# A change to a kernel

A Trainium2 kernel in raw Bass. Each change is traced through the code before it is run; then its result is given, and at the end why.

## The inputs

From the reference program:

~~~python
D_MODEL = 1024
BATCH = 1
SEQ = 1024
DEPTH = 1
SSM_GROUP = 16
SSM_GROUPS = 32
SSM_WIDTH = SSM_GROUP * SSM_GROUPS
SSM_STATE = 64
HEAD_DIM = 64
HEADS_PER_GROUP = 8
ATTN_PATTERNS = ((128, 1), (512, 4), (2048, 16))
N_ATTN_GROUPS = 3
ATTN_WIDTH = HEADS_PER_GROUP * HEAD_DIM
QKV_WIDTH = N_ATTN_GROUPS * ATTN_WIDTH
QBLK = 128
IN_WIDTH = SSM_WIDTH + 3 * QKV_WIDTH + 2 * D_MODEL
SPLIT_POINTS = (SSM_WIDTH, SSM_WIDTH + QKV_WIDTH, SSM_WIDTH + 2 * QKV_WIDTH,
                SSM_WIDTH + 3 * QKV_WIDTH, SSM_WIDTH + 3 * QKV_WIDTH + D_MODEL)
N_EXPERTS = 64
TOP_K = 8
N_EXPERT_GROUPS = 8
TOPK_GROUPS = 4
EXPERT_HIDDEN = 256
SHARED_HIDDEN = 256
ROUTED_SCALE = 2.5
DISPATCH_BLK = 128
LN_EPS = 1e-5
DEEPNORM_ALPHA = (2 * DEPTH) ** 0.25
DEEPNORM_BETA = (8 * DEPTH) ** -0.25
kernel_name = "s5_dilated_attn_gated_moe_deepnorm"
~~~

The reference program's inputs, by name, type and shape:

~~~text
x: float32 [1, 1024, 1024]
w_in: float32 [1, 1024, 7168]
b_in: float32 [1, 7168]
ssm_lam_re: float32 [1, 32, 64]
ssm_lam_im: float32 [1, 32, 64]
ssm_log_dt: float32 [1, 32]
ssm_b_re: float32 [1, 32, 64, 16]
ssm_b_im: float32 [1, 32, 64, 16]
ssm_c_re: float32 [1, 32, 16, 64]
ssm_c_im: float32 [1, 32, 16, 64]
ssm_d: float32 [1, 32, 16]
w_glu: float32 [1, 512, 512]
w_br_ssm: float32 [1, 512, 1024]
w_br_attn: float32 [1, 512, 1024]
w_out: float32 [1, 1024, 1024]
ln1_g: float32 [1, 1024]
ln1_b: float32 [1, 1024]
router_w: float32 [1, 1024, 64]
router_bias: float32 [1, 64]
exp_w_gate: float32 [1, 64, 1024, 256]
exp_w_up: float32 [1, 64, 1024, 256]
exp_w_down: float32 [1, 64, 256, 1024]
sh_w_gate: float32 [1, 1024, 256]
sh_w_up: float32 [1, 1024, 256]
sh_w_down: float32 [1, 256, 1024]
ln2_g: float32 [1, 1024]
ln2_b: float32 [1, 1024]
~~~

## The kernel

This version passes the check below. Parts that the changes do not touch are left out, as marked.

~~~python
from contextlib import ExitStack
import numpy as np
import concourse.bass as bass
from concourse import mybir
F32 = mybir.dt.float32
F32R = mybir.dt.float32r
BF16 = mybir.dt.bfloat16
FP16 = mybir.dt.float16
I32 = mybir.dt.int32
ALU = mybir.AluOpType
ACT = mybir.ActivationFunctionType
AX = mybir.AxisListType
P = 128
D = 1024
L = 1024
KD = D // P
NT = L // P
SSM_W, SSM_C, SSM_G, SSM_N = 512, 16, 32, 64
# ... lines 19 to 22 left out
NG, NH, DH = 3, 8, 64
HP = NH // 2
QKV = NG * NH * DH
IN_W = SSM_W + 3 * QKV + 2 * D
C_Q, C_K, C_V, C_GS, C_GA = SSM_W, SSM_W + QKV, SSM_W + 2 * QKV, SSM_W + 3 * QKV, SSM_W + 3 * QKV + D
NB_COL = IN_W // P
# ... lines 29 to 37 stand in the diff
ROUND = 1.5 * 2.0 ** 23
ALPHA = 2.0 ** 0.25
LN_EPS = 1e-5
LO = 2.0 ** -3
class Chain:
    def __init__(self, eng, sem):
        self.eng, self.sem, self.base, self.n = eng, sem, 0, 0
# ... lines 45 to 47 left out
    def sync(self):
        self.eng.wait_ge(self.sem, self.base + self.n)
    def do(self, ins):
        self(ins)
        self.sync()
    def loop(self, i, per_turn):
        self.before, self.n, self.per_turn = self.base + self.n, 0, per_turn
        self.base = self.before + i * per_turn
    def next_loop(self):
        assert self.n == self.per_turn, (self.n, self.per_turn)
        self.base, self.n = self.before, 0
    def end_loop(self, turns):
        assert self.n == self.per_turn, (self.n, self.per_turn)
        self.base, self.n = self.before + turns * self.per_turn, 0
# ... lines 62 to 65 left out
class Memory:
# ... lines 67 to 74 left out
    def sb(self, name, shape, dt=F32):
        return self.stack.enter_context(self.nc.sbuf_tensor(name, shape, dt))
    def ps(self, name, shape, dt=F32):
        return self.stack.enter_context(self.nc.psum_tensor(name, shape, dt))
    def sem(self, name):
        self.owner.sems.append(self.nc.alloc_semaphore(name))
        return self.owner.sems[-1]
def constants(nc, m):
    c = {}
    c["ident"] = m.sb("ident", [P, P])
# ... lines 85 to 89 left out
    def write_ident(pool):
        ident = c["ident"][:, :]
        pool.memset(ident, 0.0).then_inc(c["ident_zero"], 1)
        pool.wait_ge(c["ident_zero"], 1)
        pool.affine_select(out=ident, in_=ident, compare_op=ALU.not_equal, fill=1.0, base=0,
                           pattern=[[-1, P]], channel_multiplier=1).then_inc(c["ident_ready"], 1)
    def write_masks(pool):
        ch = Chain(pool, chain_sem)
        band, pair = (c[n][:, :] for n in ("mask_band", "mask_pair"))
        ch(pool.memset(band, 0.0))
        odd, near = parity[:, 0, :], parity[:, 1, :]
        ch(pool.iota(odd, pattern=[[-1, P]], base=0, channel_multiplier=1, allow_small_or_imprecise_dtypes=True))
# ... lines 102 to 107 left out
        ch(pool.affine_select(out=band, in_=band, compare_op=ALU.is_ge, fill=-NEG, base=0,
                              pattern=[[1, 2 * P]], channel_multiplier=-1))
        ch(pool.affine_select(out=pair, in_=pair, compare_op=ALU.is_ge, fill=-NEG, base=0,
                              pattern=[[-1, P]], channel_multiplier=1))
        ch.sync()
        ch(pool.affine_select(out=band, in_=band, compare_op=ALU.is_ge, fill=-NEG, base=P,
                              pattern=[[-1, 2 * P]], channel_multiplier=1))
# ... lines 115 to 155 left out
    ch.do(dve.tensor_tensor(ph, t["raw"][:, 1, :], dt, ALU.mult))
# ... lines 157 to 159 left out
        ch.do(stt(out=ph, in0=n, scalar=-part, in1=ph, op0=ALU.mult, op1=ALU.add))
# ... lines 161 to 164 left out
        ch(stt(out=sn, in0=sn, scalar=SIN[j], in1=sq, op0=ALU.add, op1=ALU.mult))
        ch.do(stt(out=cs, in0=cs, scalar=COS[j], in1=sq, op0=ALU.add, op1=ALU.mult))
    ch.do(stt(out=sn, in0=sn, scalar=SIN[6], in1=ph, op0=ALU.add, op1=ALU.mult))
    ch(stt(out=cs, in0=cs, scalar=COS[6], in1=sn, op0=ALU.add, op1=ALU.mult))
# ... lines 169 to 191 left out
        self.raw = m.sb("w_raw_first", [P, 2048])
# ... lines 193 to 195 left out
        self.qk_raw, self.both = by_k(self.raw[:, 0:1024]), self.raw[:, 1024:2048].rearrange("p (a b) -> p a b", a=4)
# ... lines 197 to 215 left out
        act.activation(self.q_hi, self.qk_raw, ACT.Copy, scale=-LO).then_inc(self.hi_made, 1)
# ... lines 217 to 220 left out
def mixer_input(nc, m, cst, io, xT_hi, xT_lo, keep, scr, first):
    with ExitStack() as stack:
# ... lines 223 to 263 left out
        staged, turned, copied_u, copied_w = m.sem("s5_staged"), m.sem("s5_turned"), m.sem("s5_ut"), m.sem("s5_wt")
# ... lines 265 to 268 left out
        ident = cst["ident"]
# ... lines 270 to 560 left out
class LateBuffers:
    def __init__(self, nc):
# ... lines 563 to 583 left out
        raw = [self.at(nc, 63872, "glu_raw", [P, 3, SSM_W]), self.at(nc, 94592, "glu_raw_last", [P, 1, SSM_W])]
# ... lines 585 to 602 left out
        self.raw, self.w_hi, self.w_lo = flat(late.raw[0]), flat(late.hi[0][:, :, :]), flat(late.lo[0][:, :, :])
# ... lines 604 to 630 left out
def attention(nc, m, cst, io, xT_hi, xT_lo, keep, scr, first, late, merged, opening, out_first):
    with ExitStack() as stack:
# ... lines 633 to 649 left out
        both = first.both
# ... lines 651 to 679 left out
        ident = cst["ident"]
# ... lines 681 to 695 left out
        def block_cols(g, blk, before=False):
# ... lines 697 to 770 left out
        def sp_store(sp, g, hp, half):
            cols = slice(2 * ROW * hp, 2 * ROW * hp + 2 * ROW)
# ... lines 773 to 897 left out
        def pe_units(pe, g):
# ... lines 899 to 913 left out
            more = g + 1 < NG
# ... lines 915 to 1127 left out
        NAMES = ("gs", "ga", "bs", "ba")
        KS, BANK = (KD, KD, 4, 4), (6, 4, 2, 0)
        raw, hi, lo, sig, bias = late.raw, late.hi, late.lo, late.sig, late.bias
        (y_hi, y_lo), (ya_hi, ya_lo) = late.y2, late.ya
        rhs = ((xT_hi, xT_lo), (xT_hi, xT_lo), late.y2, late.ya)
        ld_m, hi_made, lo_made, done = ([a.sem(f"m_{n}_{what}") for n in NAMES] for what in ("ld", "hi", "lo", "done"))
# ... lines 1134 to 1142 left out
        bank = lambda b: ps_all[:, b, :]
# ... lines 1144 to 1256 left out
        def pe_tail(pe):
# ... lines 1258 to 1268 left out
            for n in range(8):
                if n >= 2:
                    pe.wait_ge(z_sig, n - 1)
                c, cols = n % 4, half(n // 4)
# ... lines 1273 to 1370 left out
        def dve_products(dve, j, more, last=False):
            whole = merged[:, bass.ds(j, 1), :].rearrange("p o t -> p (o t)")
            slots = lambda h: bank(h).rearrange("p (s t) -> p s t", s=4)
# ... lines 1374 to 1428 left out
        with nc.Block() as block:
# ... lines 1430 to 1518 left out
            def _(pool):
# ... lines 1520 to 1529 left out
                with pool.Fori(2, NCH + 1) as k:
# ... lines 1531 to 1533 left out
                    col = lambda j, lo, hi: scan_prod[:, j, lo:hi].unsqueeze(2)
# ... lines 1535 to 1545 left out
                with pool.Fori(1, KD) as j:
                    pool.wait_ge(sig_made[0], 2 * j)
                    pool.wait_ge(sig_made[1], 2 * j)
                    pool.tensor_copy(late.bias[:, :].unsqueeze(2), gate_bias[:, :, bass.ds(j, 1)]).then_inc(gate_bias_ready, 1)
def by_row(t):
# ... lines 1551 to 1556 stand in the diff
        self.pos_m = flat[:, 4096:4608].rearrange("p (s e) -> p s e", s=NT)
        self.gates = flat[:, 4608:5376].bitcast(BF16).rearrange("p (s e c) -> p s e c", s=NT, e=NE)
        self.item_base = flat[:, 5376:5376 + ITEMS]
        self.item_e, self.loops = m.sb("item_e", [1, ITEMS], I32), m.sb("loops", [1, len(WIDTHS)], I32)
# ... lines 1561 to 1589 stand in the diff
        ch(pool.memset(info[:, :, 2], 1.0))
# ... lines 1591 to 1602 stand in the diff
        pool.wait_ge(sem, value)
        pool.sem_inc(self.pool_held, 1)
    def gather(self, pool, n, j, width):
        self.hold(pool, self.idx_made, n + 1)
        rows = min(width, P)
# ... lines 1608 to 1617 stand in the diff
                                 self.item_base[:, bass.ds(n, 1)].broadcast_to((P, NT)), ALU.subtract))
        dve.tensor_copy(self.info[:, :, 3:6], self.gates[:, :, bass.ds(e, 1), :].rearrange("p s o c -> p s (o c)"))
# ... lines 1620 to 1641 stand in the diff
        chi.do(tt(number, number, self.times[:, :], ALU.mult))
        tt(self.idx[j][:, :], known, number, ALU.add).then_inc(self.idx_made, 1)
def project_and_route(nc, m, cst, io, merged, it, scr, out_first):
    with ExitStack() as stack:
# ... lines 1646 to 1654 left out
        rows = lambda s: x_in[slot_of[s]]
# ... lines 1656 to 1666 left out
        raw = [whole(sh_raw), whole(w_raw)]
# ... lines 1668 to 1677 left out
        score, sel, key, gates = (table(n) for n in range(4))
# ... lines 1679 to 1688 left out
        onesf, trif = a.sb("rt_onesf", [NE, P]), a.sb("rt_trif", [NE, NE])
        slot_n, ecol = a.sb("rt_slot", [P, P]), a.sb("rt_ecol", [NE, P])
        cnt = a.sb("rt_cnt", [NE, 4])
        NX = (L - 1) // CAP
        over, big, place = a.sb("rt_over", [NE, NX]), a.sb("rt_big", [NE, NX]), a.sb("rt_place", [NE, NX])
# ... lines 1694 to 1706 stand in the diff
                 "logits_done", "logits_copied", "r_done", "score", "mask", "pos_done", "cnt_done", "over", "place_done",
                 "place_ready", "tab_done", "tab_ready", "gates", "pieces", "gu_done", "silu", "h", "h_hi", "h_lo", "dn_done", "acc",
                 "rt_patterns", "dve_ch", "pool_ch", "dve_idx")
        (done, read, eps_ready, summed, centred, squared, root, ready,
         ld_rows, turned, x_hi_made, x_lo_made, ld_r, ld_b, ld_d, r_hi_made, r_lo_made, sh_hi_made, sh_lo_made,
# ... lines 1712 to 1719 left out
        it.shares = acc_ready
        ident = cst["ident"]
# ... lines 1722 to 1728 left out
        def routing_sync(sp):
            def load_x(s):
                sp.dma_start(rows(s), x_d[:, s, :]).then_inc(ld_x[slot_of[s]], 16)
            for j in range(KD):
# ... lines 1733 to 1736 left out
                if j == 3:
                    sp.dma_start(r_raw[:, :, :], by_k("router_w")).then_inc(ld_r, 16)
                    sp.dma_start(bias[:, :], io["router_bias"].broadcast_to((P, NE))).then_inc(ld_b, 16)
                    sp.dma_start(raw[0], by_k("sh_w_gate")).then_inc(ld_sh[0], 16)
                    for t, src in ((gain, io["ln1_g"]), (shift, io["ln1_b"])):
                        sp.dma_start(t[:, :], src.broadcast_to((P, D))).then_inc(ld_rows, 16)
# ... lines 1743 to 1748 left out
            for s in range(NT):
# ... lines 1750 to 1753 left out
                if s == 3:
                    sp.dma_start(raw[1], by_k("sh_w_up")).then_inc(ld_sh[1], 16)
# ... lines 1756 to 1778 left out
        def routing_pool(pool):
# ... lines 1780 to 1786 left out
            ch(pool.iota(piece_n[:, :], pattern=[[1, NX]], base=1, channel_multiplier=0, allow_small_or_imprecise_dtypes=True))
            ch(pool.memset(at_most[:, 0:1], 1.0))
            ch(pool.memset(at_most[:, NC:NC + 1], 0.0))
            ch(pool.memset(it.item_e[:, :], 0))
# ... lines 1791 to 1797 stand in the diff
                                     pattern=[[1, P]], channel_multiplier=-1))
            ch.do(pool.affine_select(out=trif[:, :], in_=trif[:, :], compare_op=ALU.is_gt, fill=0.0, base=0,
                                     pattern=[[1, NE]], channel_multiplier=-1))
# ... lines 1801 to 1804 left out
            rest = (gates, left, left)
# ... lines 1806 to 1815 left out
        def routing_tensor(pe, read_end):
            ends = []
            def product(s, j):
                pair = s if s < 4 else s % 2
# ... lines 1820 to 1828 left out
                if j == KD - 1:
                    ins.then_inc(done, 1)
            def turn_rows(n):
# ... lines 1832 to 1840 left out
                ins.then_inc(turned, 1)
            def logits(half):
# ... lines 1843 to 1846 left out
                cols = slice(512 * half, 512 * half + 512)
# ... lines 1848 to 1851 left out
            def gate_up(n, which=(0, 1)):
                c, cols = n // 2, slice(512 * (n % 2), 512 * (n % 2) + 512)
# ... lines 1854 to 1914 left out
            pe.matmul(ps_cnt[0:NE, 8:8 + NC + 2], trif[:, :], kind[:, :], start=True, stop=True)
            pe.matmul(ps_cnt[:, 20:20 + NC + 2], onesf[:, :], kind[:, :], start=True, stop=True).then_inc(place_done, 1)
            gate_up(3)
            pe.wait_ge(place_ready, 1)
# ... lines 1919 to 1925 stand in the diff
            pe.wait_ge(sh_lo_made, 3)
            for s in range(NT):
# ... lines 1928 to 1931 left out
        def routing_scalar(act):
            for j in range(1, KD):
                if j == KD - 1:
                    act.wait_ge(out_first.last_row, 1)
                act.activation(tiles_of(act_hi[:, j, :]), tokens_of(merged[:, j, :]), ACT.Copy).then_inc(mh, 1)
# ... lines 1937 to 1939 left out
                if j == 4:
                    act.activation(w_hi[:, 0, :], out_first.w_hi, ACT.Copy).then_inc(out_first.hi_home, 1)
# ... lines 1942 to 1945 left out
                act.activation(w_hi[:, j, :], w_raw[:, j % 2, :], ACT.Copy).then_inc(wh, 1)
            act.wait_ge(ld_r, 16)
            act.activation(r_hi[:, :, :], r_raw[:, :, :], ACT.Copy).then_inc(r_hi_made, 1)
            act.wait_ge(eps_ready, 1)
            def statistics(s):
# ... lines 1951 to 1953 left out
                act.activation(junk[:, :], rows(s), ACT.Copy, accum_out=cell(s, SUM)).then_inc(summed, 1)
                act.wait_ge(summed, s + 1)
                act.activation(cell(s, NEG_MEAN), cell(s, SUM), ACT.Copy, scale=-1.0 / D).then_inc(centred, 1)
# ... lines 1957 to 1959 left out
                act.activation(cell(s, ROOT), cell(s, SQUARES), ACT.Sqrt, bias=cell(0, EPS), scale=1.0 / D).then_inc(root, 1)
            def rows_hi(s):
                for n in (2 * s, 2 * s + 1):
                    act.wait_ge(turned, n + 1)
                    if n == 0:
                        act.wait_ge(done, 4)
                    act.activation(act_hi[:, 4 * (n % 2):4 * (n % 2) + 4, P * s:P * s + P],
                                   ps_t[:, n % 2, :].rearrange("p (k t) -> p k t", k=4), ACT.Copy).then_inc(x_hi_made, 1)
            def split_hi(w, out, src, sem):
                act.wait_ge(sem, 16)
                act.activation(out, src, ACT.Copy).then_inc(sh_hi_made, 1)
# ... lines 1971 to 1987 left out
            act.activation(logits_T[:, 0:512], ps_l[0:NE, 0, :], ACT.Copy).then_inc(logits_copied, 1)
# ... lines 1989 to 1991 left out
            act.activation(logits_T[:, 512:1024], ps_l[0:NE, 1, :], ACT.Copy).then_inc(logits_copied, 1)
# ... lines 1993 to 1996 left out
            for n in range(4):
# ... lines 1998 to 2004 left out
                act.activation(h_hi[:, n // 2, 512 * (n % 2):512 * (n % 2) + 512], h[:, :], ACT.Copy).then_inc(h_hi_made, 1)
        def routing_vector(dve):
            ch, chi = Chain(dve, dve_sem), Chain(dve, dve_idx_sem)
# ... lines 2008 to 2019 left out
            def residual(s):
                dve.wait_ge(ld_x[slot_of[s]], 16 * (1 + slot_of[:s].count(slot_of[s])))
                dve.wait_ge(done, s + 1)
                pair = s if s < 4 else s % 2
                dve.scalar_tensor_tensor(out=rows(s), in0=rows(s), scalar=ALPHA, in1=ps[:, pair].rearrange("p h n -> p (h n)"),
                                         op0=ALU.mult, op1=ALU.add).then_inc(read, 1)
            def normal(s):
# ... lines 2027 to 2033 left out
                if s >= 4:
                    dve.wait_ge(stored[s % 4], 16)
                    dve.wait_ge(turned, 2 * (s - 4) + 2)
# ... lines 2037 to 2073 left out
            def share(n):
# ... lines 2075 to 2080 left out
                cols = slice(512 * (n % 2), 512 * (n % 2) + 512)
# ... lines 2082 to 2118 left out
            tt(gates, gates, tot[:, 1, :].unsqueeze(2).broadcast_to(W), ALU.mult).then_inc(gates_ready, 1)
# ... lines 2120 to 2180 left out
            def add_share(s):
                dve.wait_ge(dn_done, s + 1)
                if s < 2:
                    dve.wait_ge(turned, 2 * NT)
# ... lines 2185 to 2205 left out
def load_weights(sp, io, it, n, j, which):
    e = sp.value_load(it.item_e[0:1, bass.ds(n, 1)], min_val=0, max_val=NE - 1)
    src = [io["exp_w_gate"][0].rearrange("e (q k) n -> q e (k n)", k=KD), io["exp_w_up"][0].rearrange("e (q k) n -> q e (k n)", k=KD)]
    for w in range(2):
        if w in which:
            sp.dma_start(it.raw[j][w].unsqueeze(1), src[w][:, bass.ds(e, 1), :]).then_inc(it.ld[j][w], 16)
    if 2 in which:
        sp.dma_start(it.raw[j][2].unsqueeze(1), io["exp_w_down"][0].rearrange("e (p c) n -> p e (c n)", c=2)[:, bass.ds(e, 1), :]).then_inc(it.ld[j][2], 16)
def experts(nc, m, cst, io, scr, it, ln2, merged, out, routing):
    with ExitStack() as stack:
        a = Memory(nc, stack, m)
        QD = D // 4
        GATE, UP, DOWN = range(3)
        routing_sync, routing_tensor, routing_scalar, routing_vector, routing_pool = routing
        raw, x_main, x_rest, idx, gate_new, ld, gathered = it.raw, it.x_main, it.x_rest, it.idx, it.gate_new, it.ld, it.gathered
        hi = [a.sb(f"w_hi_{j}", [P, 2048], F32R) for j in range(2)]
        lo = [a.sb(f"w_lo_{j}", [P, 2048], F32R) for j in range(2)]
        xT = a.sb("xe", [P, KD, CAP])
# ... lines 2224 to 2242 stand in the diff
               io["exp_w_up"][0].rearrange("e (q k) n -> q e (k n)", k=KD),
               io["exp_w_down"][0].rearrange("e (p c) n -> p e (c n)", c=2)]
        by_quarter = lambda t: t.rearrange("t (q c) -> (t q) c", q=4)
        acc_rows = (scr["acc"], by_quarter(scr["acc"]))
        w3 = lambda t: t.rearrange("p (k n) -> p k n", k=KD)
        d3 = lambda t: t.rearrange("p (c n) -> p c n", c=2)
# ... lines 2249 to 2264 stand in the diff
                routing_sync(sp)
                def load(n, j, width):
                    e = sp.value_load(it.item_e[0:1, bass.ds(n, 1)], min_val=0, max_val=NE - 1)
                    free = [sp.snap(v) for v in (4 * (n - 2) + 2, 4 * (n - 2) + 4, 2 * (n - 2) + 2)]
                    rest_free = sp.snap(n - 1)
                    for w in (GATE, UP, DOWN) if width > P else (DOWN, GATE, UP):
                        if w < DOWN:
                            sp.wait_ge(gu_done, free[w])
                        if w == DOWN:
                            if width > P:
                                sp.wait_ge(rest_done, rest_free)
                            sp.wait_ge(lo_made, free[w])
                        sp.dma_start(raw[j][w].unsqueeze(1), src[w][:, bass.ds(e, 1), :]).then_inc(ld[j][w], 16)
                kinds, rest_pairs, pairs = classes(sp)
                for width, first, end in kinds:
                    with sp.Fori(first, end) as i:
                        for j in range(2):
                            load(2 * (i + 1) + j, j, width)
# ... lines 2283 to 2290 stand in the diff
            @block.gpsimd
            def _(pool):
                routing_pool(pool)
                def hold(sem, value):
                    it.hold(pool, sem, value)
                def turn(n, j, width, ahead2, pair, rests):
                    rows = min(width, P)
                    if ahead2:
                        hold(turned, 2 * n + 2)
                        if width > P:
# ... lines 2301 to 2314 stand in the diff
                                            compute_op=ALU.add).then_inc(scattered[j], 16)
                for s in range(4):
                    hold(it.acc_out[s], 32)
                kinds, rest_pairs, pairs = classes(pool)
                for width, first, end in kinds:
                    with pool.Fori(first, end) as i:
                        for j in range(2):
                            turn(2 * i + j, j, width, True, i, rest_pairs)
                turn(2 * pairs, 0, WIDTHS[-1], False, pairs, rest_pairs)
# ... lines 2324 to 2330 stand in the diff
                def turn_rows(j, uses, width):
                    rows = min(width, P)
                    pe.wait_ge(gathered[j], 16 * uses)
                    for b in range(2):
# ... lines 2335 to 2350 stand in the diff
                    pe.wait_ge(h_ready, 2 * n)
                    for w in (GATE, UP):
                        pe.wait_ge(ld[j][w], 16 * (pair + 1))
# ... lines 2354 to 2358 left out
                    if ahead1:
                        pe.wait_ge(silu_made, 2 * n + 2)
                        pe.wait_ge(it.idx_made, n + 3 if ahead2 else n + 2)
                        turn_rows(1 - j, pair + 1 + j, width)
                    pe.wait_ge(y_evac, 2 * n)
                    if width > P:
# ... lines 2365 to 2374 stand in the diff
                        cols = slice(512 * half, 512 * half + 512)
                        for c in range(2):
                            if half == 0:
                                pe.wait_ge(h_made, 2 * n + c + 1)
                            ins = mm3(pe, ps_y[0:rows, half, :], h_hi[:, c, 0:rows], h_lo[:, c, 0:rows],
                                      d3(hi[j][:, :])[:, c, cols], d3(lo[j][:, :])[:, c, cols], c == 0, c == 1)
                        ins.then_inc(y_done, 1)
                pe.wait_ge(it.shares, NT - 1)
                pe.wait_ge(it.idx_made, 2)
                turn_rows(0, 1, CAP)
                pe.wait_ge(it.shares, NT)
                for width, first, end in kinds:
                    with pe.Fori(first, end) as i:
                        for j in range(2):
                            turn(2 * i + j, j, width, True, True, i, rest_pairs)
                turn(2 * pairs, 0, WIDTHS[-1], True, False, pairs, rest_pairs)
                turn(2 * pairs + 1, 1, WIDTHS[-1], False, False, pairs, rest_pairs)
            @block.scalar
            def _(act):
                routing_scalar(act)
                def split_hi(j, uses):
                    act.wait_ge(ld[j][DOWN], 16 * uses)
                    for piece in range(2):
                        act.activation(piece_of(hi[j], piece), piece_of(raw[j][DOWN], piece), ACT.Copy).then_inc(hi_made, 1)
                def rows_in(n, width):
                    act.wait_ge(turned, 2 * n + 1)
                    out, in_ = rows_piece(0, min(width, P))
# ... lines 2402 to 2409 stand in the diff
                        act.wait_ge(gu_done, 4 * n + c + 1)
                        act.activation(silu[:, c, 0:width], ps_gu[:, 2 * GATE + c, 0:width], ACT.Silu).then_inc(silu_made, 1)
                    if ahead1:
                        act.wait_ge(y_done, 2 * n)
                        split_hi(1 - j, pair + 1 + j)
                        rows_in(n + 1, width)
# ... lines 2416 to 2424 stand in the diff
                                       scale=gate[j][0:rows, 0:1]).then_inc(y_evac, 1)
                act.wait_ge(turned, 2)
                for b, made in enumerate((x_by_act, x_by_dve)):
# ... lines 2428 to 2435 stand in the diff
                    with act.Fori(first, end) as i:
                        for j in range(2):
                            turn(2 * i + j, j, width, True, i, rest_pairs)
                turn(2 * pairs, 0, WIDTHS[-1], True, pairs, rest_pairs)
# ... lines 2440 to 2442 left out
            def _(dve):
                routing_vector(dve)
                tt = dve.tensor_tensor
                chi = Chain(dve, dve_idx_sem)
# ... lines 2447 to 2451 left out
                def rows_in(n, width):
                    dve.wait_ge(turned, 2 * n + 2)
                    out, in_ = rows_piece(1, min(width, P))
# ... lines 2455 to 2464 stand in the diff
                def hidden(n, c, width):
                    rows = min(width, P)
                    dve.wait_ge(gu_done, 4 * n + c + 3)
                    dve.wait_ge(silu_made, 2 * n + c + 1)
                    tt(h[:, c, 0:width], silu[:, c, 0:width], ps_gu[:, 2 * UP + c, 0:width], ALU.mult).then_inc(h_ready, 1)
# ... lines 2470 to 2486 left out
                kinds, rest_pairs, pairs = classes(dve)
# ... lines 2488 to 2498 left out
class OutputNorm:
    def __init__(self, m, merged, junk, scr, ln2, out):
        self.rows, self.junk, self.ln2 = merged, junk, ln2
# ... lines 2502 to 2518 left out
    def statistics(self, act):
        part, rows, junk = self.part, self.rows, self.junk
        act.wait_ge(self.eps_ready, 1)
        def total(s):
# ... lines 2523 to 2525 left out
            act.activation(junk, rows[:, s, :], ACT.Copy, accum_out=part(s, self.SUM)).then_inc(self.summed, 1)
        def centre(s):
            act.wait_ge(self.summed, s)
            act.activation(part(s, self.NEG_MEAN), part(s, self.SUM), ACT.Copy, scale=-1.0 / D).then_inc(self.centred, 1)
# ... lines 2530 to 2532 left out
        def root_of(s):
            if s:
                act.wait_ge(self.squared, s)
                act.activation(part(s, self.ROOT), part(s, self.SQUARES), ACT.Sqrt, bias=part(0, self.EPS), scale=1.0 / D).then_inc(self.root, 1)
# ... lines 2537 to 2547 left out
        part, rows, ln2 = self.part, self.rows, self.ln2
        ch = Chain(dve, self.dve_sem)
# ... lines 2550 to 2591 left out
        it = ItemRows(m, merged, scr, early_act)
# ... lines 2593 to 2595 left out
def kernel(**inputs):
# ... lines 2597 to 2620 left out
    scr = {"c_op": nc.dram_tensor("scr_c_op", (P, 2 * PAIRS, 2 * P), F32).ap(),
# ... lines 2622 to 2626 left out
           "acc": nc.dram_tensor("scr_acc", (L, D), F32).ap()}
# ... lines 2628 to 2630 left out
~~~

## The check

Each version is built for the chip and then run in the instruction-level simulator with its race detector on. The run must end, and the outputs must be finite and agree with the reference within bounds. A version can fail by a data race, a semaphore race, a deadlock, NaN or inf, wrong values, a read of memory that it has not written, or a refusal by the build. The simulator fills memory that was never written with NaN and refuses most reads of bytes that still belong to an earlier tile.

## Change 1, to the kernel above

~~~diff
--- before.py
+++ after.py
@@ -29,9 +29,11 @@
 ROW = DH + 2
 NE, EH = 64, 256
 TOPK = 8
-CAP = 160
-REST = CAP - P
-WIDTHS = (CAP, 152, 144, 136, P, 112, 96)
+CAP = 192
+REST = 32
+SETS = (CAP - P) // REST
+ONE_SET = P + REST
+WIDTHS = (CAP, ONE_SET, 152, 144, 136, P, 112, 96)
 EMPTY = 2048.0
 ITEMS = 192
 NEG = -1.0e30
@@ -1551,6 +1553,10 @@
     return t.rearrange("p (q k) -> p q k", k=KD)
 def by_chunk(t):
     return t.rearrange("p (k q) -> p q k", k=KD)
+def sets_of(width):
+    return -(-max(width - P, 0) // REST)
+def set_rows(r, width):
+    return slice(P + REST * r, min(P + REST * r + REST, width))
 class ItemRows:
     def __init__(self, m, merged, scr, act):
         flat = merged[:, :, :].rearrange("p a b -> p (a b)")
@@ -1561,29 +1567,34 @@
         self.act = act
         self.raw = [[m.sb(f"w_raw_{j}{w}", [P, 2048])[:, :] for w in range(3)] for j in range(2)]
         self.x_main = [m.sb(f"x_main_{j}", [P, D])[:, :] for j in range(2)]
-        self.x_rest = [m.sb(f"x_rest_{j}", [P, D // 4])[:, :] for j in range(2)]
+        self.x_rest = [[m.sb(f"x_rest_{j}", [P, D // 4])[:, :]] for j in range(2)]
         self.sel = m.sb("e_sel", [P, NT, 2 * P], BF16)
         m.sb("act_end", [P, 512])
-        self.gate_new = [m.sb(f"gate_new_{j}", [P, 2]) for j in range(2)]
-        self.idx = [m.sb(f"idx_{j}", [P, 2], I32) for j in range(2)]
+        self.gate_new = [m.sb(f"gate_new_{j}", [P, 1 + SETS]) for j in range(2)]
+        self.idx = [m.sb(f"idx_{j}", [P, 1 + SETS], I32) for j in range(2)]
         self.slots = m.sb("e_slots", [P, 2 * P], BF16)
         self.place = m.sb("e_place", [P, NT])
         self.info = m.sb("e_info", [P, NT, 6], BF16)
-        self.dummy, self.neg_slot, self.times = m.sb("e_dummy", [P, 2]), m.sb("e_neg_slot", [P, 2]), m.sb("e_times", [P, 2])
-        self.idx_f = m.sb("e_idx_f", [P, 2, 2])
+        self.dummy, self.neg_slot, self.times = (m.sb("e_" + n, [P, 1 + SETS]) for n in ("dummy", "neg_slot", "times"))
+        self.idx_f = m.sb("e_idx_f", [P, 2, 1 + SETS])
         self.ld = [[m.sem(f"ld_e{j}{w}") for w in range(3)] for j in range(2)]
         self.gathered = [m.sem("gathered_0"), m.sem("gathered_1")]
-        self.rest_gathered = [m.sem("rest_gathered_0"), m.sem("rest_gathered_1")]
+        self.rest_gathered = [[m.sem(f"rest_gathered_{j}{r}") for r in range(SETS)] for j in range(2)]
         self.acc_out = [m.sem(f"acc_out{j}") for j in range(4)]
         self.patterns, self.sel_ready, self.sums_done, self.idx_made, self.pool_held = (
             m.sem("it_" + n) for n in ("patterns", "sel", "sums", "idx", "pool_held"))
         quarter = lambda t: t.rearrange("t (q c) -> (t q) c", q=4)
         self.x_rows = (scr["x1"], quarter(scr["x1"]))
+    def second_set(self, m):
+        more = m.sb("x_rest_more", [P, 2, D // 4])
+        for j in range(2):
+            self.x_rest[j].append(more[:, j, :])
+        self.sel_more, self.slots_more = m.sb("e_sel_more", [P, NT, P], BF16), m.sb("e_slots_more", [P, P], BF16)
     def write_patterns(self, pool, ch):
-        rest = slice(1, 2)
         slots, info, dummy, neg_slot, times = self.slots, self.info, self.dummy, self.neg_slot, self.times
         exact = {"allow_small_or_imprecise_dtypes": True}
-        ch(pool.iota(slots[:, P:2 * P], pattern=[[0, 4], [1, REST]], base=P, channel_multiplier=0, **exact))
+        for r, quarters in enumerate((slots[:, P:2 * P], self.slots_more[:, :])):
+            ch(pool.iota(quarters, pattern=[[0, 4], [1, REST]], base=P + REST * r, channel_multiplier=0, **exact))
         ch(pool.iota(slots[:, 0:P], pattern=[[1, P]], base=0, channel_multiplier=0, **exact))
         ch(pool.iota(info[:, :, 0], pattern=[[0, NT]], base=-L, channel_multiplier=NT, **exact))
         ch(pool.iota(info[:, :, 1], pattern=[[1, NT]], base=0, channel_multiplier=0, **exact))
@@ -1591,12 +1602,12 @@
         ch(pool.iota(dummy[:, 0:1], pattern=[[0, 1]], base=L, channel_multiplier=1, **exact))
         ch(pool.iota(neg_slot[:, 0:1], pattern=[[0, 1]], base=0, channel_multiplier=-1, **exact))
         ch(pool.memset(times[:, 0:1], 1.0))
-        ch(pool.memset(times[:, 1:2], 4.0))
+        ch(pool.memset(times[:, 1:1 + SETS], 4.0))
         ch.sync()
         for q in range(4):
             rows = slice(REST * q, REST * q + REST)
-            ch.do(pool.iota(dummy[rows, rest], pattern=[[0, 1]], base=4 * (L + P) + q, channel_multiplier=4, **exact))
-            ch.do(pool.iota(neg_slot[rows, rest], pattern=[[0, 1]], base=-4 * P, channel_multiplier=-4, **exact))
+            ch.do(pool.iota(dummy[rows, 1:1 + SETS], pattern=[[4 * REST, SETS]], base=4 * (L + P) + q, channel_multiplier=4, **exact))
+            ch.do(pool.iota(neg_slot[rows, 1:1 + SETS], pattern=[[-4 * REST, SETS]], base=-4 * P, channel_multiplier=-4, **exact))
         ch.sync()
         pool.sem_inc(self.patterns, 1)
     def hold(self, pool, sem, value):
@@ -1608,10 +1619,10 @@
         pool.indirect_dma_start(out=self.x_main[j][0:rows, :], out_offset=None, in_=self.x_rows[0],
                                 in_offset=bass.IndirectOffsetOnAxis(ap=self.idx[j][0:rows, 0:1], axis=0),
                                 bounds_check=L - 1, oob_is_err=False).then_inc(self.gathered[j], 16)
-        if width > P:
-            pool.indirect_dma_start(out=self.x_rest[j], out_offset=None, in_=self.x_rows[1],
-                                    in_offset=bass.IndirectOffsetOnAxis(ap=self.idx[j][:, 1:2], axis=0),
-                                    bounds_check=4 * L - 1, oob_is_err=False).then_inc(self.rest_gathered[j], 16)
+        for r in range(sets_of(width)):
+            pool.indirect_dma_start(out=self.x_rest[j][r], out_offset=None, in_=self.x_rows[1],
+                                    in_offset=bass.IndirectOffsetOnAxis(ap=self.idx[j][:, 1 + r:2 + r], axis=0),
+                                    bounds_check=4 * L - 1, oob_is_err=False).then_inc(self.rest_gathered[j][r], 16)
     def select(self, dve, chi, n, width):
         e = dve.value_load(self.item_e[0:1, bass.ds(n, 1)], min_val=0, max_val=NE - 1)
         chi.do(dve.tensor_tensor(self.place[:, :], self.pos_m[:, :, bass.ds(e, 1)].rearrange("p s o -> p (s o)"),
@@ -1620,22 +1631,26 @@
         for s in range(NT):
             slots = 2 * P if width > P else P
             ins = dve.tensor_scalar(self.sel[:, s, 0:slots], self.slots[:, 0:slots], self.place[:, s:s + 1], None, ALU.is_equal)
+            if width > ONE_SET:
+                ins = dve.tensor_scalar(self.sel_more[:, s, :], self.slots_more[:, :], self.place[:, s:s + 1], None, ALU.is_equal)
         ins.then_inc(self.sel_ready, 1)
     def sums(self, pe, ps, n, width):
         pe.wait_ge(self.sel_ready, n + 1)
         pe.wait_ge(self.idx_made, n)
         for s in range(NT):
             ins = pe.matmul(ps[:, 0:6], self.sel[:, s, 0:P], self.info[:, s, :], start=(s == 0), stop=(s == NT - 1))
-        for s in range(NT if width > P else 0):
-            ins = pe.matmul(ps[:, 8:14], self.sel[:, s, P:2 * P], self.info[:, s, :], start=(s == 0), stop=(s == NT - 1))
+        for r in range(sets_of(width)):
+            for s in range(NT):
+                ins = pe.matmul(ps[:, 8 + 8 * r:14 + 8 * r], (self.sel_more[:, s, :] if r else self.sel[:, s, P:2 * P]), self.info[:, s, :],
+                                start=(s == 0), stop=(s == NT - 1))
         ins.then_inc(self.sums_done, 1)
     def indices(self, dve, chi, ps, n, j):
         dve.wait_ge(self.sums_done, n + 1)
         tt = dve.tensor_tensor
-        col = lambda i: ps[:, i:i + 9:8]
+        col = lambda i: ps[:, i:i + 8 * SETS + 1:8]
         known, number = self.idx_f[:, 0, :], self.idx_f[:, 1, :]
         chi(tt(known, col(2), self.neg_slot[:, :], ALU.mult))
-        chi(dve.tensor_reduce(self.gate_new[j][:, :], ps[:, 0:16].rearrange("p (c i) -> p c i", c=2)[:, :, 3:6], AX.X, ALU.add))
+        chi(dve.tensor_reduce(self.gate_new[j][:, :], ps[:, 0:8 + 8 * SETS].rearrange("p (c i) -> p c i", i=8)[:, :, 3:6], AX.X, ALU.add))
         chi.do(dve.tensor_copy(number, col(0)))
         chi(tt(known, known, self.dummy[:, :], ALU.add))
         chi.do(tt(number, number, col(1), ALU.add))
@@ -1694,13 +1709,15 @@
         NC = len(WIDTHS)
         at_most, kind, where, piece_n = a.sb("rt_at_most", [NE, NC + 1]), a.sb("rt_kind", [NE, NC + 2]), a.sb("rt_where", [NE, NC + 3]), a.sb("rt_piece", [NE, NX])
         onehot = w_raw[0:NE, 0, 0:(NX + 1) * P].rearrange("p (j n) -> p j n", j=NX + 1)
-        base_w = a.sb("rt_base_w", [NE, NX + 1, P])
+        base_c = a.sb("rt_base", [NE, NX + 1])
+        base_w = [base_c[:, j:j + 1].broadcast_to((NE, P)) for j in range(NX + 1)]
         sizes, upto, pairs = (a.sb("rt_" + n, [P, NC]) for n in ("sizes", "upto", "pairs"))
+        it.second_set(a)
         ps = a.ps("ps_wo", [P, 4, 2, 512])
         ps_t, ps_l = ps[:, 2], ps[:, 3]
         ps_s = ps[:, 0:2].rearrange("p a b c -> p (a b) c")
         ps_r = ps_t[:, 0, :].rearrange("p (s e) -> p s e", s=NT)
-        ps_pos, ps_cnt, ps_tab, ps_it = ps_l[:, 1, :], ps_l[:, 0, 0:32], ps_t[:, 1, :], ps_t[:, 0, 0:16]
+        ps_pos, ps_cnt, ps_tab, ps_it = ps_l[:, 1, :], ps_l[:, 0, 0:32], ps_t[:, 1, :], ps_t[:, 0, 0:8 + 8 * SETS]
         mh, ml, wh, wl, ld_w = out_first.mh, out_first.ml, out_first.wh, out_first.wl, out_first.ld_w
         names = ("done", "read", "eps", "summed", "centred", "squared", "root", "ready",
                  "ld_rows", "turned", "x_hi", "x_lo", "ld_r", "ld_b", "ld_d", "r_hi", "r_lo", "sh_hi", "sh_lo",
@@ -1791,7 +1808,7 @@
             ch(pool.iota(ecol[:, :], pattern=[[0, P]], base=0, channel_multiplier=1, allow_small_or_imprecise_dtypes=True))
             ch.sync()
             for j in range(NX + 1):
-                ch.do(pool.memset(base_w[:, j, :], float(CAP * j - EMPTY)))
+                ch.do(pool.memset(base_c[:, j:j + 1], float(CAP * j - EMPTY)))
             ch.do(pool.affine_select(out=low8[:, :, :], in_=low8[:, :, :], compare_op=ALU.is_gt, fill=0.0, base=0,
                                      pattern=[[1, 8], [-1, 8]], channel_multiplier=0))
             ch.do(pool.affine_select(out=tri[:, :], in_=tri[:, :], compare_op=ALU.is_gt, fill=0.0, base=0,
@@ -1919,7 +1936,7 @@
             for n, w in ((0, None), (1, base_w)):
                 cols = slice(P * n, P * n + P)
                 for j in range(NX + 1):
-                    ins = pe.matmul(ps_tab[:, cols], ecol[:, :] if w is None else base_w[:, j, :], onehot[:, j, :],
+                    ins = pe.matmul(ps_tab[:, cols], ecol[:, :] if w is None else base_w[j], onehot[:, j, :],
                                     start=(j == 0), stop=(j == NX))
             ins.then_inc(tab_done, 1)
             pe.wait_ge(h_lo_made, 4)
@@ -2224,19 +2241,19 @@
         silu, h = a.sb("e_silu", [P, 2, CAP]), a.sb("e_h", [P, 2, CAP])
         h_hi, h_lo = a.sb("e_h_hi", [P, 2, P], F32R), a.sb("e_h_lo", [P, 2, P], F32R)
         y_main = [a.sb(f"y_main_{j}", [P, D]) for j in range(2)]
-        y_rest = [a.sb(f"y_rest_{j}", [P, QD]) for j in range(2)]
-        gate = [a.sb(f"gate_{j}", [P, 2]) for j in range(2)]
-        out_idx = [a.sb(f"out_idx_{j}", [P, 2], I32) for j in range(2)]
+        y_rest = [[a.sb(f"y_rest_{j}{r}", [P, QD]) for r in range(SETS)] for j in range(2)]
+        gate = [a.sb(f"gate_{j}", [P, 1 + SETS]) for j in range(2)]
+        out_idx = [a.sb(f"out_idx_{j}", [P, 1 + SETS], I32) for j in range(2)]
         ps_gu = a.ps("ps_gu", [P, 4, 512])
         ps_t = a.ps("ps_xt", [P, 512])
         ps_y = a.ps("ps_ye", [P, 3, 512])
-        ps_it = ps_t[:, 2 * P:2 * P + 16]
+        ps_it = ps_gu[:, 3, 256:264 + 8 * SETS]
         (hi_made, lo_made, gu_done, silu_made, h_ready, h_hi_made, h_made, turned, x_by_act, x_by_dve, y_done, y_evac, idx_kept, dve_idx_sem) = (
             a.sem("ex_" + n) for n in
             ("hi", "lo", "gu", "silu", "h", "h_hi", "h_lo", "turned", "x_act", "x_dve", "y_done", "y_evac", "idx_kept", "dve_idx"))
         rest_done, rest_evac, rest_turned, rest_by_act = (a.sem("ex_rest_" + n) for n in ("done", "evac", "turned", "by_act"))
         scattered = [a.sem("scattered_0"), a.sem("scattered_1")]
-        rest_out = [a.sem("rest_out_0"), a.sem("rest_out_1")]
+        rest_out = [[a.sem(f"rest_out_{j}{r}") for r in range(SETS)] for j in range(2)]
         norm = OutputNorm(a, merged, x_main[0], scr, ln2, out)
         ident = cst["ident"]
         src = [io["exp_w_gate"][0].rearrange("e (q k) n -> q e (k n)", k=KD),
@@ -2249,16 +2266,18 @@
         piece_of = lambda t, piece: t[:, 1024 * piece:1024 * piece + 1024]
         def rows_piece(b, rows):
             return xT[:, 4 * b:4 * b + 4, 0:rows], ps_gu[:, b, :].rearrange("p (k t) -> p k t", k=4)[:, :, 0:rows]
-        def rest_piece(width):
-            return (xT[:, :, P:width].rearrange("p (q c) t -> p c q t", c=2),
-                    ps_t[:, 0:2 * P].rearrange("p (c q t) -> p c q t", c=2, q=4)[:, :, :, 0:width - P])
+        def rest_piece(r, width):
+            rows = set_rows(r, width)
+            return (xT[:, :, rows].rearrange("p (q c) t -> p c q t", c=2),
+                    ps_t[:, 2 * P * r:2 * P * r + 2 * P].rearrange("p (c q t) -> p c q t", c=2, q=4)[:, :, :, 0:rows.stop - rows.start])
         RESTS = [width for width in WIDTHS if width > P]
         def classes(eng):
             return by_class([read_end(eng, n) for n in range(len(WIDTHS))])
         def read_end(eng, n):
             return eng.value_load(it.loops[0:1, n:n + 1], min_val=n + 1, max_val=70)
         def by_class(end):
-            return [(width, end[n - 1] if n else 0, end[n]) for n, width in enumerate(WIDTHS)], end[len(RESTS) - 1], end[-1]
+            return ([(width, end[n - 1] if n else 0, end[n]) for n, width in enumerate(WIDTHS)],
+                    (end[len(RESTS) - 1], end[0]), end[-1])
         with nc.Block() as block:
             @block.sync
             def _(sp):
@@ -2283,8 +2302,6 @@
                 for name, row in (("gain", io["ln2_g"]), ("shift", io["ln2_b"])):
                     sp.dma_start(ln2[name][:, :], row.broadcast_to((P, D))).then_inc(ln2["loaded"], 16)
                 for j in range(2):
-                    sp.wait_ge(rest_out[j], 16 * rest_pairs)
-                for j in range(2):
                     sp.wait_ge(scattered[j], 16 * (pairs + 1))
                 norm.load(sp)
                 norm.store(sp)
@@ -2301,14 +2318,18 @@
                             hold(rest_turned, n + 1)
                         it.gather(pool, n + 2, j, width)
                     hold(scattered[1 - j], 16 * (pair + j))
+                    for r in range(sets_of(width)):
+                        hold(rest_out[1 - j][r], 16 * (pair + j))
+                    if width == ONE_SET and j == 0:
+                        hold(rest_out[1][1], 16 * rests[1])
                     if width > P:
-                        hold(rest_out[1 - j], 16 * (pair + j))
                         hold(rest_evac, n + 1)
-                        pool.indirect_dma_start(out=acc_rows[1], out_offset=bass.IndirectOffsetOnAxis(ap=out_idx[j][:, 1:2], axis=0),
-                                                in_=y_rest[j][:, :], in_offset=None, bounds_check=4 * L - 1, oob_is_err=False,
-                                                compute_op=ALU.add).then_inc(rest_out[j], 16)
+                    for r in range(sets_of(width)):
+                        pool.indirect_dma_start(out=acc_rows[1], out_offset=bass.IndirectOffsetOnAxis(ap=out_idx[j][:, 1 + r:2 + r], axis=0),
+                                                in_=y_rest[j][r][:, :], in_offset=None, bounds_check=4 * L - 1, oob_is_err=False,
+                                                compute_op=ALU.add).then_inc(rest_out[j][r], 16)
                     if width == P and j == 0:
-                        hold(rest_out[1], 16 * rests)
+                        hold(rest_out[1][0], 16 * rests[0])
                     hold(y_evac, 2 * n + 2)
                     pool.indirect_dma_start(out=acc_rows[0], out_offset=bass.IndirectOffsetOnAxis(ap=out_idx[j][0:rows, 0:1], axis=0),
                                             in_=y_main[j][0:rows, :], in_offset=None, bounds_check=L - 1, oob_is_err=False,
@@ -2324,7 +2345,8 @@
                 turn(2 * pairs + 1, 1, WIDTHS[-1], False, pairs, rest_pairs)
                 for j in range(2):
                     pool.wait_ge(scattered[j], 16 * (pairs + 1))
-                    pool.wait_ge(rest_out[j], 16 * rest_pairs)
+                    for r in range(SETS):
+                        pool.wait_ge(rest_out[j][r], 16 * rest_pairs[r])
             @block.tensor
             def _(pe):
                 kinds, rest_pairs, pairs = by_class(routing_tensor(pe, read_end))
@@ -2335,16 +2357,17 @@
                         for k in range(4):
                             ins = pe.transpose(ps_gu[:, b, P * k:P * k + rows], x_main[j][0:rows, 512 * b + P * k:512 * b + P * k + P], ident[0:rows, 0:rows])
                         ins.then_inc(turned, 1)
+                    for r in range(sets_of(width)):
+                        pe.wait_ge(it.rest_gathered[j][r], 16 * uses)
+                        for c in range(2):
+                            ins = pe.transpose(ps_t[:, 2 * P * r + P * c:2 * P * r + P * c + P], x_rest[j][r][:, P * c:P * c + P], ident[:, :])
                     if width > P:
-                        pe.wait_ge(it.rest_gathered[j], 16 * uses)
-                        for c in range(2):
-                            ins = pe.transpose(ps_t[:, P * c:P * c + P], x_rest[j][:, P * c:P * c + P], ident[:, :])
                         ins.then_inc(rest_turned, 1)
                 def turn(n, j, width, ahead1, ahead2, pair, rests):
                     rows = min(width, P)
                     pe.wait_ge(x_by_act, n + 1)
                     if width >= P:
-                        pe.wait_ge(rest_by_act, n + 1 if width > P else 2 * rests + 1)
+                        pe.wait_ge(rest_by_act, n + 1 if width > P else 2 * rests[0] + 1)
                     if ahead2:
                         it.sums(pe, ps_it, n + 2, width)
                     pe.wait_ge(x_by_dve, n + 1)
@@ -2365,10 +2388,12 @@
                         pe.wait_ge(h_ready, 2 * n + 2)
                         pe.wait_ge(ld[j][DOWN], 16 * (pair + 1))
                         pe.wait_ge(rest_evac, n)
-                        for c in range(2):
-                            for q in range(4):
-                                ins = pe.matmul(ps_y[REST * q:REST * q + width - P, 2, 0:QD], h[:, c, P:width],
-                                                d3(raw[j][DOWN])[:, c, QD * q:QD * q + QD], start=(c == 0), stop=(c == 1))
+                        for r in range(sets_of(width)):
+                            rows_r = set_rows(r, width)
+                            for c in range(2):
+                                for q in range(4):
+                                    ins = pe.matmul(ps_y[REST * q:REST * q + rows_r.stop - rows_r.start, 2, QD * r:QD * r + QD], h[:, c, rows_r],
+                                                    d3(raw[j][DOWN])[:, c, QD * q:QD * q + QD], start=(c == 0), stop=(c == 1))
                         ins.then_inc(rest_done, 1)
                     pe.wait_ge(lo_made, 2 * n + 2)
                     for half in range(2):
@@ -2402,8 +2427,10 @@
                     act.activation(out, in_, ACT.Copy).then_inc(x_by_act, 1)
                     if width > P:
                         act.wait_ge(rest_turned, n + 1)
-                        out, in_ = rest_piece(width)
-                        act.activation(out, in_, ACT.Copy).then_inc(rest_by_act, 1)
+                        for r in range(sets_of(width)):
+                            out, in_ = rest_piece(r, width)
+                            ins = act.activation(out, in_, ACT.Copy)
+                        ins.then_inc(rest_by_act, 1)
                 def turn(n, j, width, ahead1, pair, rests):
                     rows = min(width, P)
                     for c in range(2):
@@ -2416,9 +2443,12 @@
                     act.wait_ge(idx_kept, n + 1)
                     act.wait_ge(scattered[j], 16 * pair)
                     if width > P:
-                        act.wait_ge(rest_out[j], 16 * pair)
+                        for r in range(sets_of(width)):
+                            act.wait_ge(rest_out[j][r], 16 * pair)
                         act.wait_ge(rest_done, n + 1)
-                        act.activation(y_rest[j][:, :], ps_y[:, 2, 0:QD], ACT.Copy, scale=gate[j][:, 1:2]).then_inc(rest_evac, 1)
+                        for r in range(sets_of(width)):
+                            ins = act.activation(y_rest[j][r][:, :], ps_y[:, 2, QD * r:QD * r + QD], ACT.Copy, scale=gate[j][:, 1 + r:2 + r])
+                        ins.then_inc(rest_evac, 1)
                     for half in range(2):
                         act.wait_ge(y_done, 2 * n + half + 1)
                         act.activation(y_main[j][0:rows, 512 * half:512 * half + 512], ps_y[0:rows, half, :], ACT.Copy,
@@ -2428,8 +2458,10 @@
                     out, in_ = rows_piece(b, P)
                     act.activation(out, in_, ACT.Copy).then_inc(made, 1)
                 act.wait_ge(rest_turned, 1)
-                out, in_ = rest_piece(CAP)
-                act.activation(out, in_, ACT.Copy).then_inc(rest_by_act, 1)
+                for r in range(SETS):
+                    out, in_ = rest_piece(r, CAP)
+                    ins = act.activation(out, in_, ACT.Copy)
+                ins.then_inc(rest_by_act, 1)
                 split_hi(0, 1)
                 kinds, rest_pairs, pairs = classes(act)
                 for width, first, end in kinds:
@@ -2455,10 +2487,12 @@
                     dve.tensor_copy(out, in_).then_inc(x_by_dve, 1)
                 def keep(n, j, width, pair, rests):
                     dve.wait_ge(scattered[j], 16 * pair)
-                    if width > P:
-                        dve.wait_ge(rest_out[j], 16 * pair)
+                    for r in range(sets_of(width)):
+                        dve.wait_ge(rest_out[j][r], 16 * pair)
+                    if width == ONE_SET:
+                        dve.wait_ge(rest_out[j][1], 16 * rests[1])
                     if width == P:
-                        dve.wait_ge(rest_out[j], 16 * rests)
+                        dve.wait_ge(rest_out[j][0], 16 * rests[0])
                     dve.wait_ge(it.idx_made, n + 1)
                     dve.tensor_copy(out_idx[j][:, :], idx[j][:, :])
                     dve.tensor_copy(gate[j][:, :], gate_new[j][:, :]).then_inc(idx_kept, 1)
~~~

### Trace

1. Hunks in order.
- CAP 160→192, SETS = 64//32 = 2, ONE_SET = 160, WIDTHS has 8 entries.
- `sets_of` and `set_rows` are new.
- ItemRows: `x_rest[j]` becomes a list; `gate_new`, `idx`, `dummy`, `neg_slot`, `times` and `idx_f` get 3 columns; `rest_gathered` is per set; `second_set` adds `x_rest_more`, `sel_more`, `slots_more`.
- Patterns: a second slot iota and two-column iotas in `dummy` and `neg_slot`.
- gather, select, sums and indices run per set.
- Routing: `base_w` is a broadcast column; `ps_it` is 24 columns.
- Experts: `y_rest` and `rest_out` per set; `ps_it` moves from the `ps_t` bank to bank 3 of `ps_gu`; `rest_piece` takes r.
- `rest_pairs` is a pair of ends; sync's `rest_out` waits go.
- Pool, PE, ACT and DVE loops run over sets.

2. Index arithmetic. `slots_more` holds 160..191 four times, 128 elements. For quarter q, local partition p and set r, dummy = 4608+q+4p+128r and neg_slot = -512-4p-128r. A found slot gives 4(token-1024)+neg_slot+dummy = 4·token+q, the wanted quarter row. A missing slot gives at least 4608, above `bounds_check` 4095. The output rows start at 0, 32, 64 and 96. Correct.

3. `col(i)` is i:i+17:8, giving i, i+8 and i+16, three elements matching `neg_slot`. The reduction takes 24 columns as 3 groups of 8 and reads 3:6 of each. Sums write 0:6, 8:14 and 16:22. Unwritten columns 6, 7, 14, 15, 22 and 23 are never read.

4. Narrow widths read columns 16:22 without rewriting them. Can they be unwritten? `read_end` has min_val n+1, so class 0 has at least one pair and its turns 0 and 1 write sums for items 2 and 3 at width 192. UP writes only columns 0:192 of bank 3, so 256:280 survives; a start flag clears bits, not data. The later values are stale but finite, and no DMA uses index column 2 when `sets_of` is 1. Closed.

5. `base_w[j]` is a [64,128] view with step 0 as a stationary operand. `base_c` is [64,6], each column filled by `ch.do`. Values 192j-2048 are exact. The Trainium skill's tensor page gives fast weight load a column step range that includes 0; it states nothing against step 0. The one-hot needs 6·128 = 768 columns. The count matmuls take 8:18 and 20:30 of 32 columns. Fits.

6. Lifetime of `second_set(a)`. `a.ps("ps_wo")` takes 8 banks, and experts allocates 4+1+3 = 8 more, so the routing stack must be released before experts allocates. Do experts' buffers then land on `x_rest_more` and `sel_more`? Experts needs hi/lo 32768, xT 6144, silu and h 3072, h_hi/h_lo 2048, y_main 8192 and y_rest 4096 bytes, about 56 KiB plus small ones. The second set is allocated late in routing, behind row slots, weights and tables. The allocations that set its offset are mostly left out. An overlap seems unlikely but stays open.

7. Rows outside bounds leave `x_rest[j][1]` unwritten while the transpose reads all 128 partitions. An item of 161..191 tokens leaves such rows. No printed line clears them, nor the old `x_rest`, where items of 153..159 had the same shape. What the memory holds from earlier phases is not visible. Open risk.

8. Rest product. The loop is r outside c outside q. Set r writes bank 2 columns 256r..256r+256 at partitions 32q. Both c passes of r=0 end before r=1 starts, so its start flag clears only bits of finished groups. At width 192 both sets have 32 rows, so all 128 partitions are written. ACT waits `rest_done` n+1 before reading and PE waits `rest_evac` n before overwriting. Sound.

9. Rest transposes fill `ps_t` 0:256 and 256:512, one bank. PE waits `rest_by_act` n+1 in turn n before transposing n+1, and ACT increments only on the last set's copy, after the earlier copy in its FIFO. At startup ACT makes two copies and one increment. Width 128 waits 2·rests[0]+1, with rests[0] = end[4] for the five rest widths. Counts hold.

10. `ps_it` in bank 3: can sums(n+2) meet DVE's `hidden(n-1,1)` read? PE's turn n-1 passed `h_made` 2(n-1)+2 before the second c of its y product, and h_lo follows the hidden product. So that read is over. For n=0, `it.shares` NT is waited before the loops. Closed.

11. The other side: `indices(n+2)` reads bank 3 after `sums_done` n+3, while PE goes on to UP c=1 in bank 3. The printed `idx_made` n+3 wait stands after the gate/up product. The columns 0:192 and 256:280 are disjoint, so no bytes race. Could they collide on the bank, as the Trainium skill's PSUM page warns? Bank 3 follows the other gate/up groups, many K-chunk products of 192 columns, several microseconds; indices is a handful of small DVE operations. An overlap needs DVE held late, for instance by `keep`. The product lines and DVE's turn are left out. Possible, not certain.

12. Scatter order. Turn (pair i, j) holds `rest_out[1-j][r]` at 16(i+j). When width 192 ends, width 160 with j=0 holds `rest_out[1][1]` at 16·end[0]; width 128 holds `rest_out[1][0]` at 16·end[4]. Every class has a pair, so neither transition is skipped. `keep` has matching waits before overwriting `out_idx`. Sync's removed waits are covered: pool's later scatters come behind these holds and `scattered` is waited on sync.

13. Gathers. Items n+2 use turn n's width, and `turn_rows` for n+1 waits uses pair+1+j of each set it reads. At the first width-160 turn, item n+1 in buffer 1 has set 1 gathered and unread; no later gather rewrites it. `rest_turned` n+1 holds before set 0 and 1 are refilled. No mismatch.

14. Weighing. Index, semaphore and accumulation traces agree. The riskiest new access is the `ps_it` read in bank 3: bytes are disjoint and `sums_done` orders data, but the bank is kept apart from UP c=1 only by time. Next come unfilled rows of `x_rest_more` and its placement. None is shown certain, so the forecast leans narrowly to passing, with a bank conflict as the main rival.

Verdict before the run: it passes the check (chance of passing: 55 in 100).

### Result

The version failed with a data race.

~~~text
PsumBankConflict: PSUM bank conflict (core 0): DVE READ(ps_gu) and the earlier PE WRITE(ps_gu) both use PSUM bank 3, partitions 0-31, and nothing orders them: the earlier instruction is PE instruction #5374 and engine DVE is only synchronized with PE instructions through #5345.
Prior Instruction I-12500 :  PE Matmult out=[dt.float32@ps_gu_set+1536:[[2048, 128], [1, 192]]] in=[dt.float32@xe_set+768:[[1536, 128], [1, 192]], dt.float32@w_raw_01_set+1152:[[2048, 128], [1, 128]]] start_tensor_calc=False stop_tensor_calc=False tile_size=(128, 128) tile_position=(0, 0) 
Current Instruction I-16111 : DVE TensorTensor wait:S[it_sums]>=R[DVE_tmp_16108] out=[dt.float32@e_idx_f_set:[[6, 128], [1, 3]]] in=[dt.float32@ps_gu_set+1794:[[2048, 128], [8, 3]], dt.float32@e_neg_slot_set:[[3, 128], [1, 3]]] op=AluOpType.mult  update:S[ex_dve_idx]++1
~~~

## Trying a fix

Step 11 found this: PE #5374 is the UP c=1 product in bank 3 (`ps_gu`+1536, `w_raw_01`), and DVE reads `ps_it` at +1794, ordered only through #5345. UP must wait for `idx_made`.

~~~diff
--- before.py
+++ after.py
@@ -2374,4 +2374,6 @@
                     pe.wait_ge(h_ready, 2 * n)
                     for w in (GATE, UP):
+                        if w == UP and ahead2:
+                            pe.wait_ge(it.idx_made, n + 3)
                         pe.wait_ge(ld[j][w], 16 * (pair + 1))
                         for c in range(2):
~~~

Sums for n+2 precede the indices, whose last operation raises `idx_made` to n+3; UP now starts after every bank 3 index read. DVE reached that read without synchronizing with UP, so a cycle is unlikely, though its turn is left out. The later wait for the same count is harmless. Remaining risks are placement of `x_rest_more`, its unfilled rows, and a fault at a width transition that this stop hid. Passing is more likely than not. Chance of passing: 70 in 100.

The patched version passed the check.

The run confirms that PE's wait closes the reported pair; the patched version was not run on a chip. It cures the fault and gives up the overlap of the index operations with all of UP, though only c=1 uses bank 3. "UP must wait" is too strong: DVE could instead wait for `gu_done` at 4n+4 before `indices` reads. That it would not deadlock is likely, but rests on left-out lines.

## Why change 1 failed

The rule comes from the message and from the Trainium skill's PSUM page: two engines that access one bank and quadrant at the same time collide, even at disjoint columns. `sums_done` orders the read after the sums, not against UP, which follows them on PE.

Before the change `ps_it` lay in the `ps_t` bank. PE's next writes there, the rest transposes in `turn_rows`, stand behind the wait for `idx_made`, and `rest_by_act` is waited before the sums.

A chip could raise the error and return wrong data whenever the accesses overlap; not run.

The trace in hindsight. Step 11 had the exact pair and the cited rule, then let elapsed time stand in for an order: "Possible, not certain". The check asks whether a wait orders the two accesses, and the printed lines show none. DVE's turn is left out, so an order could still have come from there; the open question was that wait, not how long the products take.

Step 14 repeated the slip by saying that the bank is kept apart "only by time" and still leaning to a pass. Step 10 checked the earlier side of the bank's use, and it holds. Step 6's items add to 56320 bytes, 55 KiB rather than about 56.

The open risks of steps 6 and 7, the placement of `x_rest_more` and its unfilled rows, remain in the patched version, which still gathers and transposes set 1; that run met no failure from them.

To carry over. When a PSUM region moves into another bank, list every access by each engine to that bank and quadrant, and require that waits, directly or through a chain, order each cross-engine pair; disjoint columns and an expected time gap order nothing.
